# A change to a kernel

A Trainium2 kernel in raw Bass. Each change is traced through the code before it is run; then its result is given, and at the end why.

## The inputs

From the reference program:

~~~python
D_MODEL = 2048
BATCH = 1
SEQ = 256
DEPTH = 1
N_MIXERS = 4
GROUP_WIDTH = D_MODEL // N_MIXERS
N_HEADS_GLA = 4
N_HEADS_GDN = 4
N_POOL_GROUPS = 4
N_HEADS_FOX = 4
HEAD_DIM = GROUP_WIDTH // 4
GLA_KEY_DIM = HEAD_DIM // 2
GLA_GATE_RANK = 16
GLA_GATE_TAU = 16.0
GDN_CONV = 4
POOL_WINDOWS = (2, 4, 8, 16)
POOL_GROUP_DIM = GROUP_WIDTH // N_POOL_GROUPS
CHUNK = 64
FOX_BLOCK = 128
D_FF = 256 * int(math.ceil(8 * D_MODEL / 3 / 256))
FFN_CONV = 3
EPS = 1e-6
IN_SPLITS = (
    N_HEADS_GLA * GLA_KEY_DIM,
    N_HEADS_GLA * GLA_KEY_DIM,
    GROUP_WIDTH,
    GROUP_WIDTH,
    GLA_GATE_RANK,
    3 * GROUP_WIDTH,
    GROUP_WIDTH,
    N_HEADS_GDN,
    N_HEADS_GDN,
    GROUP_WIDTH,
    GROUP_WIDTH,
    GROUP_WIDTH,
    GROUP_WIDTH,
    N_HEADS_FOX,
)
IN_WIDTH = sum(IN_SPLITS)
SPLIT_IDX = tuple(sum(IN_SPLITS[:i + 1]) for i in range(len(IN_SPLITS) - 1))
HEAD_DIM_2 = 64
NSA_HEADS = 16
NSA_KV_HEADS = 2
NSA_HPG = NSA_HEADS // NSA_KV_HEADS
NEG = -1e30
def setup_inputs(seed=0):
    out = dict(first_inputs(seed))
    for name, value in second_inputs(seed + 1).items():
        if name != "x":
            out[name + "_2"] = value
    return out
def setup_inputs(seed=0):
    import zlib
    import numpy as np
    out = dict(_drawn_inputs(seed))
    spreads = {}
    factors = {'gla_w_lr': 3.4,
     'gla_b_lr': 8.0,
     'gla_norm': 4.491,
     'gdn_a_log': 6.163,
     'gdn_norm': 5.134,
     'pool_scale': 3.726,
     'fox_f_bias': 116.848,
     'ffn_conv_b': 8.0,
     'attn_norm_2': 7.218,
     'cmp_pos_k_2': 8.0,
     'sinks_2': 38.136,
     'ffn_norm_2': 41.7,
     'final_norm_2': 22.082,
     'cmp_pos_v_2': 8.0}
    for name, (base, spread) in spreads.items():
        noise = np.random.default_rng([zlib.crc32(name.encode()), seed]).standard_normal(out[name].shape)
        drawn = base * np.exp(spread * noise) if base else spread * noise
        out[name] = jnp.asarray(drawn.astype(out[name].dtype))
    for name, factor in factors.items():
        out[name] = (out[name] * factor).astype(out[name].dtype)
    return out
~~~

## The kernel

This version passes the check below. Parts that the changes do not touch are left out, as marked.

~~~python
from contextlib import ExitStack
import concourse.bass as bass
import numpy as np
from concourse import mybir
ALU = mybir.AluOpType
ACT = mybir.ActivationFunctionType
F32 = mybir.dt.float32
I32 = mybir.dt.int32
U32 = mybir.dt.uint32
X_AXIS = mybir.AxisListType.X
P = 128
T = 256
NT = T // P
D = 2048
KT = D // P
NB = 512
SLOTS = 4
KS = KT // SLOTS
# ... lines 19 to 26 left out
POOL_U, FOX_Q, FOX_K, FOX_V, FOX_F, W1 = 3608, 4120, 4632, 5144, 5656, 5660
QA, KC, VC, KSL, VSL, KW, VW, GATE, QB, KB, VB, W2 = 0, 1024, 1152, 1280, 1408, 1536, 1664, 1792, 1840, 2864, 2992, 3120
NCMP = 15
# ... lines 30 to 36 stand in the diff
VEC = {
    "norm_mix": (0, 0, 16), "norm_ffn": (0, 16, 16), "attn_norm": (0, 32, 16), "ffn_norm2": (0, 48, 16),
    "gdn_conv": (0, 64, 48), "gla_b": (0, 112, 2), "gla_norm": (0, 114, 1), "gdn_norm": (0, 115, 1), "pool_scale": (0, 116, 4),
    "conv01": (1, 0, 88), "pos_k": (1, 88, 16), "pos_v": (1, 104, 16),
    "conv2": (2, 0, 44), "conv_b": (2, 44, 44), "b_mod1": (2, 88, 32),
    "b_mod2": (3, 0, 32),
# ... lines 43 to 45 left out
def tables():
# ... lines 47 to 52 left out
    cols["ones"] = np.ones((P, P))
# ... lines 54 to 74 left out
    hot = np.zeros((P, 384))
    for m in range(256):
        hot[bucket[m], m] = 1
# ... lines 78 to 85 left out
    at, off = {}, 0
    for name, c in cols.items():
        at[name] = (off, c.shape[1])
        off += c.shape[1]
    return at, np.concatenate([np.asarray(c, np.float32) for c in cols.values()], axis=1)
TAB_AT, TAB = tables()
# ... lines 92 to 107 left out
        self.eng, self.at, self.own, self.n, self.turn = eng, at, own, {}, None
    def __call__(self, ins, name=None, wait=True):
# ... lines 110 to 116 left out
        self.per, self.turn, self.before = per, i, dict(self.n)
# ... lines 118 to 123 left out
def build(nc, a, out, scratch, dbg):
    ctx = ExitStack()
    sb = lambda n, s, d=F32: ctx.enter_context(nc.sbuf_tensor(n, s, d))
    sems = {}
    def sem(name):
        name = STEP_OF[name][0] if name in STEP_OF else name
        if name not in sems:
            sems[name] = ctx.enter_context(nc.semaphore(name))
        return sems[name]
    def at(name, n):
        return sem(name), n + STEP_OF[name][1] if name in STEP_OF else n
    tab = sb("tab", [P, TAB.shape[1]])
    tb = lambda name, w=None: tab[:, TAB_AT[name][0]:TAB_AT[name][0] + (w or TAB_AT[name][1])]
    ident = tb("ident")
    ones = tb("ones")
    vrows = sb("vrows", [P, 4, P])
    vcols = sb("vcols", [P, 4, P])
    vc = lambda name, k=0, n=1: vcols[:, VEC[name][0], VEC[name][1] + k:VEC[name][1] + k + n]
    small = sb("small", [P, 4 + 4 + 4 + 16])
    x = sb("x", [P, NT, D])
    ring = sb("ring", [P, SLOTS, KS, NB])
    hT = sb("hT", [P, KT, T])
# ... lines 146 to 150 left out
    mod_col = sb("mod_col", [P, 64])
    stat = sb("stat", [P, 32])
    arena = sb("arena", [P, 12800])
    ps = ctx.enter_context(nc.psum_tensor("ps", [P, 8, NB], F32))
    flat_proj = proj[:].rearrange("p t n -> p (t n)")
    def carve(base, sizes):
        views, off = {}, 0
        for name, shape in sizes.items():
            n = int(np.prod(shape))
            v = base[:, off:off + n]
            if len(shape) == 2:
                v = v.rearrange("p (a b) -> p a b", b=shape[1])
            elif len(shape) == 3:
                v = v.rearrange("p (a b c) -> p a b c", b=shape[1], c=shape[2])
            views[name] = v
            off += n
        assert off <= base.shape[1], (off, base.shape)
        return views
    fox = carve(arena[:], {
        "q": (4, T), "k": (4, T), "z": (1, 8), "e": (1, 8), "l": (1, 8), "cum": (1, 8), "decay": (4, 384), "logit": (4, 384),
        "max": (1, 8), "sum": (1, 8), "rec": (1, 8), "pT": (4, 384)})
    pool = carve(hT[:].rearrange("p k t -> p (k t)"), {"u": (4, T + 16), "w": (4, T + 16), "w2": (4, T + 16), "pw": (4, P), "w_lr": (1, T)})
    act_store = flat_proj[:, 0:44 * T].rearrange("p (k t) -> p k t", t=T)
    w1v = {n: a[n].rearrange("(k p) n -> p k n", p=P) for n in ("w_in", "w_out", "ffn_w_gate", "ffn_w_up", "w_in_2", "w_out_2", "peer_wq_2")}
# ... lines 175 to 180 stand in the diff
    w_lr = pool["w_lr"][0:16, 0, :]
    gla = carve(arena[:], {
# ... lines 183 to 192 left out
    gdn = carve(arena[:], {
        "in": (12, 260), "conv": (12, T), "gate": (4, T), "sq": (8, T), "beta": (1, 8), "z": (1, 8), "e": (1, 8), "l": (1, 8), "u1": (1, 8),
        "g": (1, 8), "cum": (1, 8), "ecum": (1, 8), "fac": (2, 8), "decay": (1, 4), "state": (4, P), "new": (4, P), "u": (8, P)})
    gdn |= carve(flat_proj, {"rows": (8, P), "erows": (8, P), "dT": (8, P), "LT": (8, P), "off": (8, P), "inv": (8, P), "invT": (8, P),
                             "X": (8, P), "attnT": (8, P), "wT": (8, P), "kb": (4, T)})
    gdn |= carve(hT[:].rearrange("p k t -> p (k t)"), {"k_end": (2, 8, P), "k_w": (8, P), "v_b": (8, P)})
    ffn = carve(arena[:], {"y": (1, NB), "y2": (2, NB), "gate": (4, T), "act": (2, 4, T)})
    p2 = flat_proj[:, 0:NT * W2].rearrange("p (t n) -> p t n", t=NT)
    DOWN = FF // P // SLOTS
# ... lines 202 to 205 left out
    hyb = carve(arena[:], {"bias": (32, T), "v": (3, 4, 192), "p": (2, 2, T), "pT": (2, 4, P)})
    hyb |= carve(hT[:].rearrange("p k t -> p (k t)"), {"xk": (4, T), "kT": (6, T), "q": (2, 2, T), "hid": (2, 30), "kc": (2, 15)})
    hyb |= carve(flat_proj[:, NT * W2:], {"w1": (2, 16, P), "v_cmp": (2, 192), "q_in": (2, NT, P)})
    hst = carve(vrows[:].rearrange("p a b -> p (a b)"), {
# ... lines 210 to 213 left out
    bias_rows = arena[0:32, 4 * 3 * MB:4 * 3 * MB + 384]
    KCOL = (KSL, KW, KB)
    VCOL = (VSL, VW, VB)
    HEADS, TOP = 8, 16
# ... lines 218 to 228 stand in the diff
    at_u, pick_u = peer["at_u"].bitcast(U32), peer["pick_u"].bitcast(U32)
# ... lines 230 to 236 stand in the diff
        def load(name, dst, src):
            sp.dma_start(dst, src).then_inc(sem(name), 16)
# ... lines 239 to 242 left out
        def slot_load(view, u, s, first, cols, w, turn=0):
            if not first:
                sp.wait_ge(*at("unit_used", turn + (u + s - SLOTS + 1)))
            sp.dma_start(ring[:, s, :, 0:w], view[:, KS * s:KS * (s + 1), cols]).then_inc(sem(f"slot{s}"), 16)
        for name, (tile, r0, n) in VEC.items():
            src = {"norm_mix": "norm_mix", "norm_ffn": "norm_ffn", "attn_norm": "attn_norm_2", "ffn_norm2": "ffn_norm_2",
                   "gdn_conv": "gdn_conv", "gla_b": "gla_b_lr", "gla_norm": "gla_norm", "gdn_norm": "gdn_norm",
                   "pool_scale": "pool_scale", "conv01": "ffn_conv_w", "pos_k": "cmp_pos_k_2", "pos_v": "cmp_pos_v_2",
                   "conv2": "ffn_conv_w", "conv_b": "ffn_conv_b", "b_mod1": "b_mod", "b_mod2": "b_mod"}[name]
            skip = {"conv2": 88, "b_mod2": 48}.get(name, 0)
# ... lines 253 to 260 left out
        def stream(view, blk, n, tail, first=0):
            with sp.Fori(first, n) as i:
                for s in range(SLOTS):
                    slot_load(view, blk * SLOTS, s, False, bass.ds(i * NB, NB), NB, i * SLOTS)
            if tail:
                for s in range(SLOTS):
                    slot_load(view, (blk + n) * SLOTS, s, False, slice(n * NB, n * NB + tail), tail)
# ... lines 268 to 271 left out
        sp.wait_ge(*at("unit_used", SLOTS * BLK["out1"]))
# ... lines 273 to 282 left out
        with sp.Fori(0, 11) as i:
            for m, name in enumerate(("ffn_w_gate", "ffn_w_up")):
                for s in range(SLOTS):
                    slot_load(w1v[name], (BLK["up"] + m) * SLOTS, s, False, bass.ds(i * NB, NB), NB, i * (2 * SLOTS))
        wd = a["ffn_w_down"].rearrange("(j s p) n -> p j s n", s=SLOTS, p=P)
        with sp.Fori(0, DOWN) as i:
            for s in range(SLOTS):
                sp.wait_ge(*at("unit_used", i * SLOTS + (BLK["down"] * SLOTS + s - SLOTS + 1)))
                sp.dma_start(ring[:, s, :, :], wd[:, bass.ds(i, 1), s, :].rearrange("p o (k n) -> p (o k) n", n=NB)).then_inc(sem(f"slot{s}"), 16)
# ... lines 292 to 299 left out
        load("bias_in", hyb["bias"], bass.AP(scratch.tensor, 0, [[1, P], [384, 32], [1, T]]))
        stream(w1v["w_in_2"], BLK["in2"], 6, W2 - 6 * NB)
# ... lines 302 to 308 stand in the diff
        sp.wait_ge(*at("out_saved", 32))
    @block.gpsimd
    def _(pool_eng):
        def mod_load(cols, j):
            pool_eng.dma_start(mod["ring"][:, j % 4], w_mod[:, 2 * j:2 * j + 2, cols]).then_inc(sem(f"mod_slot{j % 4}"), 16)
        for j in range(4):
            mod_load(slice(0, MB), j)
        pool_eng.memset(gates[:], 0.0).then_inc(sem("gates_zero"), 1)
        for j in range(4, MOD_UNITS):
            pool_eng.wait_ge(*at("mod_used", j - 3))
            mod_load(slice(0, MB), j)
        with pool_eng.Fori(1, 12) as i:
            for j in range(MOD_UNITS):
                pool_eng.wait_ge(*at("mod_used", i * MOD_UNITS + (j - 3)))
                pool_eng.sem_inc(sem("pool_turn"), 1)
                mod_load(bass.ds(i * MB, MB), j)
        plink = Chain(pool_eng, at, "pool_chain")
        pool_eng.wait_ge(*at("unit_used", SLOTS * BLK["out1"]))
# ... lines 327 to 332 left out
        pool_eng.wait_ge(g0, n0)
# ... lines 334 to 337 left out
        inv = tb("pool_inv").rearrange("p (g n) -> p g n", n=16)
        for g, win in enumerate(WINS):
            src = (pw, pw2)[g % 2]
            plink(pool_eng.tensor_tensor(src[:, g, 16:32], src[:, g, 16:32], inv[:, g, :], ALU.mult))
            plink(pool_eng.tensor_scalar(src[:, g, 32:N], src[:, g, 32:N], 1.0 / win, None, ALU.mult))
            plink(pool_eng.tensor_tensor(src[:, g, 16:N], src[:, g, 16:N], pu[:, g, 16:N], ALU.subtract), "pool_delta")
        for n in range(16):
# ... lines 345 to 347 left out
            pool_eng.wait_ge(*at("pair_k", n + 1))
            qv = gla["q"][:, g, :].rearrange("p (c t) -> p c t", c=4)[:, :, t0:CH].unsqueeze(2).to_broadcast([P, 4, 8, CH - t0])
            plink(pool_eng.tensor_tensor(d, d, qv, ALU.mult), "pair_q", wait=False)
        for phase, table in enumerate((a["peer_u_2"], a["peer_v_2"])):
            for t in range(NT):
                pool_eng.wait_ge(*at("experts", t + 1))
                base = PICKS * (NT * phase + t)
                with pool_eng.Fori(0, PICKS // (2 * ROWS)) as i:
                    for half in range(2):
                        pool_eng.wait_ge(*at("row_used", i * (2 * ROWS) + (base + ROWS * half + 1)))
                        pool_eng.tensor_copy(expert_now[:, half, :], expert[:, t, bass.ds(i * (2 * ROWS) + ROWS * half, ROWS)]).then_inc(sem("experts_now"), 1)
                        for s in range(ROWS):
                            if s == 0:
                                pool_eng.wait_ge(*at("experts_now", i * 2 + (base // ROWS + half + 1)))
                            pool_eng.wait_ge(*at("row_used", i * (2 * ROWS) + (base + ROWS * half + s + 1)))
                            pool_eng.sem_inc(sem("pool_turn"), 1)
                            pool_eng.indirect_dma_start(row_slots[s], None, table, bass.IndirectOffsetOnAxis(expert_now[:, half, s:s + 1], 0))\
                                    .then_inc(sem(f"row{s}"), 16)
    @block.scalar
    def _(act):
        link = Chain(act, at, "act_chain")
# ... lines 369 to 372 left out
        act.copy(vcols[:, 0:3, 0:120], turned[:, 0:3, 0:120]).then_inc(sem("vcols"), 1)
        act.copy(vcols[:, 3, 0:32], turned[:, 3, 0:32]).then_inc(sem("vcols"), 1)
# ... lines 375 to 384 left out
        def norm_cols(n, scale, shift):
            for g in range(0, 8, 2):
                act.wait_ge(*at("hT_turned", n * 8 + g + 1))
                for k in range(2):
                    f = 2 * g + k
                    ins = act.activation(hT[:, f, :], ps[:, g % 4, T * k:T * (k + 1)], ACT.Identity, scale=scale[:, f:f + 1],
                                         bias=shift[:, f:f + 1] if shift is not None else 0.0)
                ins.then_inc(sem("hT_act"), 1)
        def evac(blk, n, dst, tail, tiles=1):
            def one(turn, cols, b, w):
                act.wait_ge(*at("unit_used", turn + SLOTS * (blk + b + 1)))
                pair = 2 * (b % 2)
                act.copy(dst[:, 0:tiles, cols], ps[:, pair:pair + tiles, 0:w]).then_inc(sem("evac_act"), 1)
# ... lines 398 to 406 left out
        act.wait_ge(*at("mod_cols", 1))
# ... lines 408 to 428 left out
        for h in range(4):
            act.wait_ge(*at("fox_pT", h + 1))
            act.copy(fox["pT"][:, h, :], ps[:, 5 + h % 2, 0:384]).then_inc(sem("fox_pT_out"), 1)
# ... lines 432 to 445 left out
        for b in range(2):
            act.wait_ge(*at("ke_turned", b + 1))
            act.copy(gla["ke_tok"][0:CH, 4 * b:4 * b + 4, :], ps[0:CH, 5 + b, :].rearrange("p (n d) -> p n d", d=P)).then_inc(sem("ke_tok"), 1)
        for n in range(16):
# ... lines 450 to 452 left out
            if n % 3 == 2 and n < 12:
                act.wait_ge(*at("gate_sum", n // 3 + 1))
                act.copy(gate_pairs[:, n // 3], ps[:, 6:8, :]).then_inc(sem("gate_out"), 1)
# ... lines 456 to 501 left out
        act.copy(flat("inv")[:, NB:2 * NB], ps[:, 5, :]).then_inc(sem("inv_out"), 1)
        for lv in range(1, len(LEVELS)):
            act.wait_ge(*at("inv_x", lv))
            act.copy(flat("X")[:, 0:NB], ps[:, 4, :])
            act.copy(flat("X")[:, NB:2 * NB], ps[:, 5, :]).then_inc(sem("inv_x_out"), 1)
        act.wait_ge(*at("gdn_w", 1))
        act.copy(flat("wT")[:, 0:NB], ps[:, 6, :])
        act.copy(flat("wT")[:, NB:2 * NB], ps[:, 7, :]).then_inc(sem("gdn_w_out"), 1)
        head_norm(1, gdn["sq"].rearrange("p a b -> p (a b)")[:, 0:1024])
        def residual_evac(blk, ev):
            for i in range(4):
                act.wait_ge(*at("unit_used", SLOTS * (blk + i + 1)))
                if i or ev > 12:
                    act.wait_ge(*at("added", ev // 23 * 4 + i))
                act.copy(ffn["y"][:, 0, :], ps[:, 2 * (i % 2), :]).then_inc(sem("evac_act"), 1)
# ... lines 517 to 522 left out
        with act.Fori(0, 11) as i:
            act.wait_ge(*at("unit_used", i * 8 + SLOTS * (BLK["up"] + 1)))
            act.wait_ge(*at("up_free", i + 1))
            for f in range(4):
                act.activation(ffn["gate"][:, f, :], ps[:, f, 0:T], ACT.Identity, scale=vcols[:, 2, bass.ds(i * 4 + f, 1)],
                               bias=vcols[:, 2, bass.ds(i * 4 + (44 + f), 1)]).then_inc(sem("conv_tap2"), 1)
# ... lines 529 to 531 left out
        for j in range(2):
            act.copy(ffn["act"][:, j], act_store[:, 4 * j:4 * j + 4, :]).then_inc(sem("staged"), 1)
        with act.Fori(2, DOWN - 1, 2) as i:
            for par in range(2):
                act.wait_ge(*at("unit_used", i * SLOTS + SLOTS * (BLK["down"] - 1 + par)))
                act.copy(ffn["act"][:, par], act_store[:, bass.ds(i * 4 + 4 * par, 4), :]).then_inc(sem("staged"), 1)
        act.wait_ge(*at("unit_used", SLOTS * (BLK["down"] + DOWN - 2)))
        act.copy(ffn["act"][:, 0], act_store[:, 4 * (DOWN - 1):4 * DOWN, :]).then_inc(sem("staged"), 1)
# ... lines 540 to 545 left out
        act.wait_ge(*at("evac_vec", EVB["out2"] + 2))
        act.wait_ge(*at("evac_act", EVB["out2"] + 2))
# ... lines 548 to 550 left out
        for m in range(2):
            act.wait_ge(*at("cmp_hid", m + 1))
            act.wait_ge(*at("cmp_hb", m + 1))
            act.activation(hyb["hid"][:, m, :], ps[:, 2 + m, 0:30], ACT.Gelu_apprx_tanh, bias=hst["hb"][:, 0, m:m + 1]).then_inc(sem("cmp_gelu"), 1)
# ... lines 555 to 565 left out
        def turned_out(i, g, u):
# ... lines 567 to 570 left out
            act.copy(hyb["pT"][0:r, u % 2, 0:n, :], ps[0:r, 4 + u % 2, 0:P * n].rearrange("p (a b) -> p a b", b=P)).then_inc(sem("att_pT"), 1)
        act.wait_ge(*at("q_zero", 1))
        for g in range(2):
            with act.Fori(0, 4) as i:
# ... lines 575 to 583 left out
                    turned_out(i, g, u)
        residual_evac(BLK["out2"], EVB["out2"])
        act.wait_ge(*at("x_done", 4))
# ... lines 587 to 599 stand in the diff
            act.activation(best, best, ACT.Exp).then_inc(sem("best_exp"), 1)
        for t in range(NT):
            act.wait_ge(*at("h_done", t + 1))
            act.activation(peer["h"][:, t, :], peer["h"][:, t, :], ACT.Gelu_apprx_tanh).then_inc(sem("h_gelu"), 1)
# ... lines 604 to 606 left out
    def _(pe):
        pe.wait_ge(*at("tab_in", 32))
        pe.wait_ge(*at("rows_in", 16 * len(VEC)))
        for j, n in enumerate(VROWS):
            ins = pe.transpose(ps[:, 7, P * j:P * j + n], vrows[0:n, j, :], ident[0:n, 0:n])
        ins.then_inc(sem("vec_T"), 1)
# ... lines 613 to 620 stand in the diff
        def norm_turn(n):
            pe.wait_ge(*at("xs_vec", n + 1))
# ... lines 623 to 633 left out
        def project(lhs, blk, ev, n, tail, by_vec=True):
            def one(i, step, b, w):
# ... lines 636 to 638 left out
                for s in range(SLOTS):
                    pe.wait_ge(sem(f"slot{s}"), i * (16 * step) + 16 * (blk + b + 1))
# ... lines 641 to 644 left out
                    ins.then_inc(sem("unit_used"), 1)
            with pe.Fori(0, n // 2) as i:
# ... lines 647 to 653 left out
        project(hT, BLK["in1"], EVB["in1"], 11, W1 - 11 * NB, by_vec=False)
# ... lines 655 to 662 left out
            ins.then_inc(sem("turned"), 1)
        pe.wait_ge(*at("evac_act", EVB["out1"] + 2))
# ... lines 665 to 671 stand in the diff
        pe.matmul(ps[:, 4, 4:8], ones, lf[:, 0:4], start=False, stop=True, skip_group_check=True).then_inc(sem("fox_cum"), 1)
        pe.wait_ge(*at("fox_cum_out", 1))
        for h in range(4):
            for t in range(NT):
                ins = pe.transpose(ps[:, 5 + h // 2, (NT * (h % 2) + t) * P:(NT * (h % 2) + t + 1) * P],
                                   fox["cum"][:, 0, 4 * t + h:4 * t + h + 1].to_broadcast([P, P]), ident)
# ... lines 678 to 690 stand in the diff
            if h >= 2:
                pe.wait_ge(*at("fox_out", h - 1))
            v = [proj[:, t, FOX_V + P * h:FOX_V + P * (h + 1)] for t in range(NT)]
            pT = fox["pT"][:, h, :]
            pe.matmul(ps[:, bank, 0:P], v[0], pT[:, 0:P], start=True, stop=True)
            pe.matmul(ps[:, bank, P:T], v[0], pT[:, P:2 * P], start=True, stop=False)
            pe.matmul(ps[:, bank, P:T], v[1], pT[:, 2 * P:3 * P], start=False, stop=True).then_inc(sem("fox_o"), 1)
# ... lines 698 to 709 left out
        pe.wait_ge(*at("fox_pT_out", 4))
        for g in range(4):
# ... lines 712 to 717 stand in the diff
        pe.wait_ge(*at("mixer_w_in", 32))
        pe.wait_ge(*at("fox_out", 4))
# ... lines 720 to 787 left out
        pe.matmul(ps[:, 0, 0:8], tb("tri_chunk"), gsm("g"), start=True, stop=True).then_inc(sem("gdn_cum"), 1)
# ... lines 789 to 870 left out
        with pe.Fori(0, 11) as i:
            for m, free in enumerate(("gate_free", "up_free")):
                pe.wait_ge(sem(free), i + 1)
                for s in range(SLOTS):
                    pe.wait_ge(sem(f"slot{s}"), i * 32 + 16 * (BLK["up"] + m + 1))
# ... lines 876 to 879 left out
                    ins.then_inc(sem("unit_used"), 1)
        pe.wait_ge(*at("gate_free", 12))
        pe.wait_ge(*at("up_free", 12))
        def down_group(i, j, par, start, stop):
            pe.wait_ge(*at("staged", i + (j + 1)))
            for s in range(SLOTS):
                pe.wait_ge(sem(f"slot{s}"), i * 16 + 16 * (BLK["down"] + j + 1))
# ... lines 887 to 890 left out
                ins.then_inc(sem("unit_used"), 1)
# ... lines 892 to 900 left out
        pe.wait_ge(*at("evac_act", EVB["out2"] + 2))
        pe.wait_ge(*at("evac_vec", EVB["out2"] + 2))
        pe.wait_ge(*at("kv_twice", 1))
        for i, bank in enumerate((0, 1, 4, 5, 6)):
# ... lines 905 to 924 left out
        def score(i, g, u):
# ... lines 926 to 930 left out
            for h in range(2):
                head = bass.ds(i * 2 + (8 * g + h + (16 if br == "ban" else 0)), 1)
                if br == "cmp":
                    n = (7, 15)[t]
                    keys, cols = hyb["kc"][:, g, 0:n], slice(off + 31, T, 16)
                else:
                    n = P * (t + 1)
                    keys, cols = hyb["kT"][:, 2 * ("slc", "win", "ban").index(br) + g, 0:n], slice(off, off + n)
# ... lines 939 to 969 left out
        for g in range(2):
            with pe.Fori(0, 4) as i:
# ... lines 972 to 976 left out
                score(i, g, 0)
                score(i, g, 1)
                score(i, g, 2)
                for u in range(NU):
                    turn_p(i, g, u)
                    if u + 3 < NU:
                        score(i, g, u + 3)
# ... lines 984 to 987 left out
        project(yT, BLK["out2"], EVB["out2"], 4, 0)
        pe.wait_ge(*at("x_done", 4))
        norm_turn(3)
        pe.wait_ge(*at("keys_in", 16))
# ... lines 992 to 1011 stand in the diff
    @block.vector
    def _(vec):
        link = Chain(vec, at, "vec_chain")
        vec.memset(stat[:, 14:15], 0.0).then_inc(sem("evac_vec"), 2 + EVB["out1"])
        vec.memset(stat[:, 15:16], 0.0).then_inc(sem("evac_act"), 2)
        def norm(n, scaled=True):
            vec.wait_ge(*at("squares", 2 * n + 2))
            vec.tensor_scalar(stat[:, 2:4], stat[:, 0:2], 1.0 / D, EPS, ALU.mult, ALU.add).then_inc(sem("mean_sq"), 1)
# ... lines 1020 to 1024 left out
        def norm_cols(n, scale, shift):
            for g in range(1, 8, 2):
                vec.wait_ge(*at("hT_turned", n * 8 + g + 1))
                for k in range(2):
                    f = 2 * g + k
                    bank = ps[:, g % 4, T * k:T * (k + 1)]
# ... lines 1031 to 1035 left out
        def evac(blk, n, dst, tail):
            def one(turn, cols, b, w):
                vec.wait_ge(*at("unit_used", turn + SLOTS * (blk + b + 1)))
# ... lines 1039 to 1046 left out
        acc = mod["acc"].rearrange("p a b -> p (a b)")
        flat_gates = gates[:].rearrange("p g n -> p (g n)")
        vec.wait_ge(*at("cond", 1))
        def mod_blocks(first, n, dst, off, fresh):
            with vec.Fori(0, n) as i:
                link.begin(i, vec_chain=MOD_UNITS, mod_used=MOD_UNITS)
                to = dst[:, bass.ds(i * MB + off, MB)]
                for j in range(MOD_UNITS):
                    vec.wait_ge(*at(f"mod_slot{j % 4}", i * 32 + 16 * (2 * first + j // 4 + 1)))
                    for r in range(2):
                        w, c = mod["ring"][:, j % 4, r], c_col[:, 2 * j + r:2 * j + r + 1]
                        if fresh and j == r == 0:
                            ins = vec.tensor_scalar(to, w, c, None, ALU.mult)
                        else:
                            ins = vec.scalar_tensor_tensor(out=to, in0=w, scalar=c, in1=to, op0=ALU.mult, op1=ALU.add)
                        link(ins, "mod_used" if r else None)
# ... lines 1063 to 1069 stand in the diff
        vec.wait_ge(*at("bias_rows_ps", 1))
        link(vec.tensor_tensor(bias_rows, ps[0:32, 6, 0:384], tb("bias_neg")[0:32, :], ALU.add), "bias_rows")
        norm(0)
        mod_blocks(2, 2, acc, 2 * MB, True)
        vec.wait_ge(*at("vcols", 2))
        mod_finish(0, vc("b_mod1", 0, 32), vc("norm_mix", 0, 16))
        norm_cols(0, mod_col[:, 16:32], mod_col[:, 0:16])
        vec.wait_ge(*at("gate_bias_in", 32))
        mod_blocks(4, 2, flat_gates, 0, False)
        mod_blocks(6, 4, acc, 0, True)
        mod_blocks(10, 2, flat_gates, D, False)
        vec.wait_ge(*at("small_in", 64))
        vec.wait_ge(*at("evac_act", EVB["out1"] + 2))
# ... lines 1083 to 1087 left out
        link(vec.tensor_tensor(z2, proj[:, :, FOX_F:FOX_F + 4], small[:, 0:4].unsqueeze(1).to_broadcast([P, NT, 4]), ALU.add))
        link(vec.scalar_tensor_tensor(out=fox["e"], in0=fox["z"], scalar=-1.0, in1=fox["z"], op0=ALU.mult, op1=ALU.max), "abs_z")
        for j in range(2):
            vec_turn(vec.tensor_copy(fox["k"][:, 2 * j:2 * j + 2, :], taken(FOX_T + 2 + j).rearrange("p (h t) -> p h t", h=2)))
# ... lines 1092 to 1098 stand in the diff
        link(vec.tensor_copy(fox["cum"][:, 0, :], ps[:, 4, 0:8]), "fox_cum_out")
        vec.wait_ge(*at("fox_rows", 1))
        neg2 = tb("neg_tri").unsqueeze(1).to_broadcast([P, 2, P])
        for b in range(2):
            rows = ps[:, 5 + b, :].rearrange("p (h t k) -> p h t k", h=2, t=2)
            hh = slice(2 * b, 2 * b + 2)
            vec.tensor_tensor(fox["decay"][:, hh, 0:P], rows[:, :, 0, :], neg2, ALU.add)
            vec.tensor_copy(fox["decay"][:, hh, P:2 * P], rows[:, :, 0, :])
            link(vec.tensor_tensor(fox["decay"][:, hh, 2 * P:3 * P], rows[:, :, 1, :], neg2, ALU.add))
        for h in range(4):
            bank = (4, 7)[h % 2]
            vec.wait_ge(*at("fox_score", h + 1))
            for t in range(NT):
                r = slice((0, P)[t], (P, 3 * P)[t])
                ins = vec.scalar_tensor_tensor(out=fox["logit"][:, h, r], in0=ps[:, bank, r], scalar=fox["cum"][:, 0, 4 * t + h:4 * t + h + 1],
                                               in1=fox["decay"][:, h, r], op0=ALU.add, op1=ALU.subtract)
            link(ins, "fox_logit")
        fm = fox["max"][:, 0, :]
# ... lines 1117 to 1122 stand in the diff
            r = slice((0, P)[t], (P, 3 * P)[t])
            rec = fox["rec"][:, 0, 4 * t:4 * t + 4].unsqueeze(2).to_broadcast([P, 4, P * (t + 1)])
            link(vec.tensor_tensor(fox["logit"][:, :, r], fox["logit"][:, :, r], rec, ALU.mult), "fox_p")
# ... lines 1126 to 1133 left out
        for g in range(2):
            ins = vec.tensor_scalar(gla["z"][:, g, :], ps[:, 4, T * g:T * (g + 1)], vc("gla_b", g), None, ALU.add)
        link(ins, "gla_z_out")
        link(vec.scalar_tensor_tensor(out=gla["e"], in0=gla["z"], scalar=-1.0, in1=gla["z"], op0=ALU.mult, op1=ALU.max), "abs_z")
        vec.wait_ge(*at("ln_z", 2))
        link(vec.scalar_tensor_tensor(out=gla["z"], in0=gla["z"], scalar=0.0, in1=gla["e"], op0=ALU.min, op1=ALU.subtract))
        for g in range(2):
            ins = vec.tensor_tensor_scan(gla["b"][:, g, :], tb("scan_reset"), gla["z"][:, g, :], 0.0, ALU.mult, ALU.add)
# ... lines 1142 to 1177 left out
        for c in range(3):
            vec.wait_ge(*at("gla_dstate", c + 1))
            for h in range(4):
                g, r = h // 2, slice(CH * (h % 2), CH * (h % 2) + CH)
                st, ds = gla["state"][r, g, :], ps[r, 4, T * g + P * (h % 2):T * g + P * (h % 2 + 1)]
# ... lines 1183 to 1207 left out
        link(vec.scalar_tensor_tensor(out=gdn["e"], in0=gdn["z"], scalar=-1.0, in1=gdn["z"], op0=ALU.mult, op1=ALU.max), "abs_z")
# ... lines 1209 to 1217 left out
        link(vec.scalar_tensor_tensor(out=gdn["z"], in0=gdn["z"], scalar=0.0, in1=gdn["g"], op0=ALU.max, op1=ALU.add))
        vec.wait_ge(*at("gdn_alog", 1))
        link(vec.scalar_tensor_tensor(out=by_tile(gsm("g")), in0=by_tile(gsm("z")), scalar=-1.0,
                                      in1=gdn["decay"].to_broadcast([P, NT, 4]), op0=ALU.mult, op1=ALU.mult), "gdn_g")
# ... lines 1222 to 1236 left out
        link(vec.scalar_tensor_tensor(out=q4, in0=q4, scalar=HD ** -0.5, in1=gdn["sq"][:, 0:4, :], op0=ALU.mult, op1=ALU.mult), "qk_norm")
# ... lines 1238 to 1292 left out
        for c in range(4):
# ... lines 1294 to 1297 left out
            if c < 3:
                vec.wait_ge(*at("gdn_dstate", c + 1))
                vec.wait_ge(*at("gdn_o", c + 1))
                for h in range(4):
                    st, ds = gdn["state"][:, h, :], ps[:, 5, P * h:P * (h + 1)]
# ... lines 1303 to 1312 left out
        def residual_add(blk, ev, gate):
            for i in range(4):
                r = slice(NB * i, NB * (i + 1))
                vec.wait_ge(*at("unit_used", SLOTS * (blk + i + 1)))
# ... lines 1317 to 1333 left out
        with vec.Fori(0, 11) as i:
# ... lines 1335 to 1345 left out
            vec.wait_ge(*at("unit_used", i * 8 + SLOTS * (BLK["up"] + 2)))
            link(vec.tensor_tensor(act_store[:, bass.ds(i * 4, 4), :], ffn["gate"], ps[:, 4:8, 0:T], ALU.mult), "up_free", wait=False)
        link.end(11)
        vec.wait_ge(*at("unit_used", SLOTS * (BLK["down"] + DOWN)))
# ... lines 1350 to 1366 left out
        vec.wait_ge(*at("evac_act", EVB["out2"] + 2))
        vec.wait_ge(*at("evac_vec", EVB["out2"] + 2))
# ... lines 1369 to 1408 left out
        def weigh(i, g, u):
# ... lines 1410 to 1420 left out
            link(vec.tensor_tensor(p, p, s.unsqueeze(2).to_broadcast([P, 2, n]), ALU.mult), "att_p", wait=False)
# ... lines 1422 to 1449 left out
        link(vec.tensor_copy(peer["keysT"], ps[:, 4, 0:2 * P].rearrange("p (s n) -> p s n", s=2)), "keys_out")
        def top16(n, scores, values, places):
            for half in range(2):
                r = slice(8 * half, 8 * half + 8)
                for c in range(n):
                    ins = vec.max(out=values(c)[:, r], in_=scores(c))
                link(ins)
                for c in range(n):
                    ins = vec.max_index(out=places(c)[:, r], in_max=values(c)[:, r], in_values=scores(c))
                link(ins)
                if half == 0:
                    for c in range(n):
                        ins = vec.match_replace(out=scores(c), in_to_replace=values(c)[:, r], in_values=scores(c), imm_value=-3.0e38)
                    link(ins)
# ... lines 1464 to 1475 stand in the diff
            link(vec.tensor_tensor(sums, val[:, :, 0, :].unsqueeze(3).to_broadcast(wide), val[:, :, 1, :].unsqueeze(2).to_broadcast(wide), ALU.add))
# ... lines 1477 to 1494 stand in the diff
            many = [P, HEADS, TOP]
            link(vec.tensor_tensor(weight, best, best[:, :, 0:1].to_broadcast(many), ALU.subtract))
            link(vec.tensor_copy(best, weight), "best_shift")
            vec.wait_ge(*at("best_exp", t + 1))
            total = peer["total"][:, 0, HEADS * t:HEADS * (t + 1)]
            link(vec.tensor_reduce(total, best, X_AXIS, ALU.add))
            link(vec.reciprocal(total, total))
            link(vec.tensor_tensor(weight, best, total.unsqueeze(2).to_broadcast(many), ALU.mult))
        def arrived(i, base, s):
            vec.wait_ge(*at(f"row{s % ROWS}", i * 32 + 16 * (base // ROWS + s // ROWS + 1)))
        for s in range(ROWS):
            link(vec.memset(stat[:, 25:26], 0.0), "row_used")
        def dot_rows(i, t):
            for s in range(16):
                arrived(i, PICKS * t, s)
                slot = row_slots[s % ROWS]
                link(vec.tensor_tensor_reduce(slot, slot, xs[:, t], 1.0, 0.0, ALU.mult, ALU.add, peer["h16"][:, 0, s:s + 1]), "row_used", wait=(s == 15))
            link(vec.tensor_copy(peer["h"][:, t, bass.ds(i * 16, 16)], peer["h16"][:, 0, :]))
        vec.wait_ge(*at("score_out", 4))
# ... lines 1514 to 1524 stand in the diff
                add_sides(1)
                choose_sums(1, range(0, 4))
# ... lines 1527 to 1533 left out
        with vec.Fori(0, PICKS // 16) as i:
            link.begin(i, vec_chain=1, row_used=16)
            dot_rows(i, 1)
        link.end(PICKS // 16)
        link(vec.memset(stat[:, 27:28], 0.0), "h_done")
        for t in range(NT):
            vec.wait_ge(*at("h_gelu", t + 1))
            link(vec.tensor_tensor(peer["weight"][:, t, :], peer["weight"][:, t, :], peer["h"][:, t, :], ALU.mult))
            with vec.Fori(0, PICKS // 16) as i:
# ... lines 1543 to 1545 left out
                    link(vec.scalar_tensor_tensor(out=x[:, t], in0=row_slots[s % ROWS], scalar=peer["weight"][:, t, bass.ds(i * 16 + s, 1)], in1=x[:, t],
                                                  op0=ALU.mult, op1=ALU.add), "row_used")
# ... lines 1548 to 1577 left out
~~~

## The check

Each version is built for the chip and then run in the instruction-level simulator with its race detector on. The run must end, and the outputs must be finite and agree with the reference within bounds. A version can fail by a data race, a semaphore race, a deadlock, NaN or inf, wrong values, a read of memory that it has not written, or a refusal by the build. The simulator fills memory that was never written with NaN and refuses most reads of bytes that still belong to an earlier tile.

## Change 1, to the kernel above

~~~diff
--- before.py
+++ after.py
@@ -30,7 +30,7 @@
 WINS = (2, 4, 8, 16)
 BLK = {}
 _b = 0
-for _n, _c in (("in1", 12), ("out1", 4), ("up", 22), ("down", 11), ("in2", 7), ("out2", 4), ("wq", 4)):
+for _n, _c in (("in1", 12), ("out1", 4), ("up", 22), ("down", 11), ("in2", 7), ("out2", 4), ("wq", 8)):
     BLK[_n] = _b
     _b += _c
 EVB = {"in1": 0, "out1": 12, "in2": 16, "out2": 23}
@@ -175,6 +175,7 @@
     w_mod = a["w_mod"].rearrange("(p k) n -> p k n", k=KT)
     MB = 1024
     mod = carve(arena[:], {"ring": (4, 2, MB), "acc": (4, MB)})
+    MOD_BANK = (7, 3)
     MOD_UNITS = KT // 2
     pair_buf = lambda n: (gla["pair"][:, 0], gla["pair"][:, 1], hT[:].rearrange("p k t -> p (k t)"))[n % 3][:, 0:32 * (CH - 8 * (n % 8))]
     gate_pairs = gates[:].rearrange("p g (q b n) -> p (g q) b n", b=2, n=NB)
@@ -218,11 +219,10 @@
     PICKS = HEADS * TOP
     SIDES = 2 * HEADS
     peer = carve(arena[:], {"q": (SIDES, T), "score": (2, SIDES, P), "sum": (2, SIDES // 2, 256)})
-    peer |= carve(arena[:], {"hot": (PICKS, TOP)})
-    peer |= carve(hT[:].rearrange("p k t -> p (k t)"), {
-        "val": (2 * SIDES, TOP), "at_f": (2 * SIDES, TOP), "hi_f": (2, PICKS), "lo_f": (2, PICKS), "e1": (2, PICKS), "e2": (2, PICKS), "total": (1, 2 * HEADS)})
+    choice = [carve(base, {"hot": (PICKS, TOP), "val": (SIDES, TOP), "at_f": (SIDES, TOP), "hi_f": (1, PICKS), "lo_f": (1, PICKS), "e1": (1, PICKS), "e2": (1, PICKS)})
+              for base in (flat_proj, arena[:])]
     spare = flat_proj[:, 4 * D:]
-    peer |= carve(spare, {"best": (2 * HEADS, TOP), "h": (2, PICKS), "weight": (2, PICKS), "keys": (2, P), "keysT": (2, P), "h16": (1, 16),
+    peer |= carve(spare, {"best": (2 * HEADS, TOP), "h": (2, PICKS), "weight": (2, PICKS), "keys": (2, P), "keysT": (2, P), "h16": (1, 16), "total": (1, 2 * HEADS),
                           "at_u": (2 * SIDES, TOP), "pick_u": (2 * HEADS, TOP), "expert": (2, PICKS), "now": (2, 8)})
     row_slots = [ring[:, s].rearrange("p k n -> p (k n)") for s in range(4)] + [flat_proj[:, D * s:D * (s + 1)] for s in range(4)]
     ROWS = len(row_slots)
@@ -230,7 +230,6 @@
     part_u = carve(hst["w2"].rearrange("p a b -> p (a b)"), {"x": (1, PICKS)})["x"][:, 0, :].bitcast(U32)
     expert = peer["expert"].bitcast(I32)
     expert_now = peer["now"].bitcast(I32)
-    WQ_END = SLOTS * (BLK["wq"] + 4)
     block = ctx.enter_context(nc.Block())
     @block.sync
     def _(sp):
@@ -302,7 +301,8 @@
         sp.wait_ge(*at("x_done", 3))
         load("norm_in", gates[:, 0, :], a["ffn_norm_2"].partition_broadcast(P))
         stream(w1v["w_out_2"], BLK["out2"], 4, 0)
-        stream(w1v["peer_wq_2"], BLK["wq"], 4, 0)
+        for t in range(NT):
+            stream(w1v["peer_wq_2"], BLK["wq"] + 4 * t, 4, 0)
         for t in range(NT):
             sp.wait_ge(*at("out_row", t + 1))
             sp.dma_start(out[0, P * t:P * (t + 1), :], x[:, t]).then_inc(sem("out_saved"), 16)
@@ -587,13 +587,13 @@
         act.dma_start(peer["keys"], a["peer_subkeys_2"].rearrange("s n d -> n s d")).then_inc(sem("keys_in"), 16)
         norm(4)
         norm_cols(3, vc("ffn_norm2", 0, 16), None)
-        with act.Fori(0, 4) as i:
-            act.wait_ge(*at("unit_used", i * SLOTS + SLOTS * (BLK["wq"] + 1)))
-            act.copy(peer["q"][:, bass.ds(i * 4, 4), :], ps[:, 0:4, 0:T]).then_inc(sem("wq_out"), 1)
         for t in range(NT):
+            with act.Fori(0, 4) as i:
+                act.wait_ge(*at("unit_used", i * SLOTS + SLOTS * (BLK["wq"] + 4 * t + 1)))
+                act.copy(peer["q"][:, bass.ds(i * 4, 4), P * t:P * (t + 1)], ps[:, 0:4, 0:P]).then_inc(sem("wq_out"), 1)
             for b in range(4):
                 act.wait_ge(*at("keys_scored", t * 4 + b + 1))
-                act.copy(peer["score"][:, t, 4 * b:4 * b + 4, :], ps[:, (4 - 4 * t) + b, :].rearrange("p (a b) -> p a b", b=P)).then_inc(sem("score_out"), 1)
+                act.copy(peer["score"][:, t, 4 * b:4 * b + 4, :], ps[:, 4 + b, :].rearrange("p (a b) -> p a b", b=P)).then_inc(sem("score_out"), 1)
         for t in range(NT):
             act.wait_ge(*at("best_shift", t + 1))
             best = peer["best"][:, HEADS * t:HEADS * (t + 1), :]
@@ -613,8 +613,9 @@
         pe.matmul(ps[0:32, 6, 0:384], rel[:], tb("bucket")[0:32, :], start=True, stop=True).then_inc(sem("bias_rows_ps"), 1)
         def mod_sums(n):
             pe.wait_ge(*at("mod_used", (4, 12)[n] * MOD_UNITS))
+            bank = MOD_BANK[n]
             for j in range(32):
-                ins = pe.matmul(ps[:, 7, j:j + 1], mod["acc"].rearrange("p a b -> p (a b)")[:, P * j:P * (j + 1)], ones[:, 0:1], start=True, stop=True)
+                ins = pe.matmul(ps[:, bank, j:j + 1], mod["acc"].rearrange("p a b -> p (a b)")[:, P * j:P * (j + 1)], ones[:, 0:1], start=True, stop=True)
             ins.then_inc(sem("mod_sum"), 1)
         pe.wait_ge(*at("vcols", 2))
         mod_sums(0)
@@ -665,7 +666,6 @@
         pe.wait_ge(*at("evac_vec", EVB["out1"] + 2))
         for g in range(FOX_T, GLA_T):
             turn(g)
-        mod_sums(1)
         pe.wait_ge(*at("fox_lf", 1))
         lf = fox["z"][:, 0, :]
         pe.matmul(ps[:, 4, 0:8], tb("tri"), lf, start=True, stop=False, skip_group_check=True)
@@ -678,13 +678,13 @@
         ins.then_inc(sem("fox_rows"), 1)
         for g in range(FOX_T, POOL_T):
             pe.wait_ge(*turn_taken(g))
-        pe.wait_ge(*at("mod_cols", 2))
         for h in range(4):
             bank = (4, 7)[h % 2]
             if h >= 2:
                 pe.wait_ge(*at("fox_logit", h - 1))
             pe.matmul(ps[:, bank, 0:P], fox["q"][:, h, 0:P], fox["k"][:, h, 0:P], start=True, stop=True)
             pe.matmul(ps[:, bank, P:3 * P], fox["q"][:, h, P:T], fox["k"][:, h, :], start=True, stop=True).then_inc(sem("fox_score"), 1)
+        mod_sums(1)
         def fox_values(h):
             bank = (4, 7)[h % 2]
             pe.wait_ge(*at("fox_pT_out", h + 1))
@@ -712,6 +712,7 @@
             src = (pool["w"], pool["w2"])[g % 2]
             ins = pe.matmul(ps[:, 5 + g // 2, T * (g % 2):T * (g % 2 + 1)], pool["pw"][:, g, :], src[:, g, 16:T + 16], start=True, stop=True)
         ins.then_inc(sem("pool_y"), 1)
+        pe.wait_ge(*at("mod_cols", 2))
         for g in range(GLA_T, GDN_T):
             turn(g)
         pe.wait_ge(*turn_taken(GLA_T + 4))
@@ -992,20 +993,23 @@
         for s in range(2):
             ins = pe.transpose(ps[:, 4, P * s:P * (s + 1)], peer["keys"][:, s, :], ident)
         ins.then_inc(sem("keys_turned"), 1)
-        with pe.Fori(0, 4) as i:
-            pe.wait_ge(*at("wq_out", i + 1))
-            for s in range(SLOTS):
-                pe.wait_ge(sem(f"slot{s}"), i * 16 + 16 * (BLK["wq"] + 1))
-                for k in range(KS):
-                    for f in range(4):
-                        ins = pe.matmul(ps[:, f, 0:T], ring[:, s, k, P * f:P * (f + 1)], hT[:, KS * s + k, :],
-                                        start=(s == 0 and k == 0), stop=(s == SLOTS - 1 and k == KS - 1))
-                ins.then_inc(sem("unit_used"), 1)
-        pe.wait_ge(*at("wq_out", 5))
-        pe.wait_ge(*at("keys_out", 1))
         for t in range(NT):
+            with pe.Fori(0, 4) as i:
+                pe.wait_ge(*at("wq_out", i + (4 * t + 1)))
+                for s in range(SLOTS):
+                    pe.wait_ge(sem(f"slot{s}"), i * 16 + 16 * (BLK["wq"] + 4 * t + 1))
+                    for k in range(KS):
+                        for f in range(4):
+                            ins = pe.matmul(ps[:, f, 0:P], ring[:, s, k, P * f:P * (f + 1)], hT[:, KS * s + k, P * t:P * (t + 1)],
+                                            start=(s == 0 and k == 0), stop=(s == SLOTS - 1 and k == KS - 1))
+                    ins.then_inc(sem("unit_used"), 1)
+            pe.wait_ge(*at("wq_out", 4 * t + 5))
+            if t == 0:
+                pe.wait_ge(*at("keys_out", 1))
+            else:
+                pe.wait_ge(*at("score_out", 4))
             for c in range(SIDES):
-                ins = pe.matmul(ps[:, 4 - 4 * t + c // 4, P * (c % 4):P * (c % 4 + 1)], peer["q"][:, c, P * t:P * (t + 1)], peer["keysT"][:, c % 2, :],
+                ins = pe.matmul(ps[:, 4 + c // 4, P * (c % 4):P * (c % 4 + 1)], peer["q"][:, c, P * t:P * (t + 1)], peer["keysT"][:, c % 2, :],
                                 start=True, stop=True)
                 if c % 4 == 3:
                     ins.then_inc(sem("keys_scored"), 1)
@@ -1063,7 +1067,7 @@
             link.end(n)
         def mod_finish(n, bias, weight):
             vec.wait_ge(*at("mod_sum", n + 1))
-            link(vec.tensor_tensor(mod_col[:, 32 * n:32 * n + 32], ps[:, 7, 0:32], bias, ALU.add))
+            link(vec.tensor_tensor(mod_col[:, 32 * n:32 * n + 32], ps[:, MOD_BANK[n], 0:32], bias, ALU.add))
             scale = mod_col[:, 32 * n + 16:32 * n + 32]
             link(vec.scalar_tensor_tensor(out=scale, in0=scale, scalar=1.0, in1=weight, op0=ALU.add, op1=ALU.mult), "mod_cols")
         mod_blocks(0, 2, acc, 0, True)
@@ -1092,7 +1096,6 @@
         vec.wait_ge(*at("pool_zero", 3))
         for j in range(2):
             vec_turn(vec.tensor_copy(pool["u"][:, 2 * j:2 * j + 2, 16:T + 16], taken(POOL_T + j).rearrange("p (h t) -> p h t", h=2)))
-        mod_finish(1, vc("b_mod2", 0, 32), vc("norm_ffn", 0, 16))
         vec.wait_ge(*at("ln_z", 1))
         link(vec.scalar_tensor_tensor(out=fox["z"], in0=fox["z"], scalar=0.0, in1=fox["l"], op0=ALU.min, op1=ALU.subtract), "fox_lf")
         vec.wait_ge(*at("fox_cum", 1))
@@ -1117,6 +1120,7 @@
         vec.tensor_reduce(fm[:, 0:4], fox["logit"][:, :, 0:P], X_AXIS, ALU.max)
         link(vec.tensor_reduce(fm[:, 4:8], fox["logit"][:, :, P:3 * P], X_AXIS, ALU.max))
         link(vec.tensor_scalar(fm, fm, -1.0, None, ALU.mult), "fox_max")
+        mod_finish(1, vc("b_mod2", 0, 32), vc("norm_ffn", 0, 16))
         vec.wait_ge(*at("fox_exp", 8))
         link(vec.reciprocal(fox["rec"], fox["sum"]))
         for t in range(NT):
@@ -1464,12 +1468,12 @@
         side = lambda t, c: SIDES * t + c
         head = lambda t, h: HEADS * t + h
         def choose_sides(t, cs):
-            top16(len(cs), lambda n: peer["score"][:, t, cs[n], :], lambda n: peer["val"][:, side(t, cs[n]), :], lambda n: at_u[:, side(t, cs[n]), :])
+            top16(len(cs), lambda n: peer["score"][:, t, cs[n], :], lambda n: choice[t]["val"][:, cs[n], :], lambda n: at_u[:, side(t, cs[n]), :])
         def halves(name, t):
-            return peer[name][:, SIDES * t:SIDES * (t + 1), :].rearrange("p (h s) n -> p h s n", s=2)
+            return choice[t][name].rearrange("p (h s) n -> p h s n", s=2)
         def add_sides(t):
             mine = slice(SIDES * t, SIDES * (t + 1))
-            link(vec.tensor_copy(peer["at_f"][:, mine, :], at_u[:, mine, :]))
+            link(vec.tensor_copy(choice[t]["at_f"], at_u[:, mine, :]))
             val = halves("val", t)
             wide = [P, HEADS, TOP, TOP]
             sums = peer["sum"][:, t].rearrange("p h (i j) -> p h i j", i=TOP)
@@ -1477,18 +1481,19 @@
         def choose_sums(t, hs):
             top16(len(hs), lambda n: peer["sum"][:, t, hs[n], :], lambda n: peer["best"][:, head(t, hs[n]), :], lambda n: pick_u[:, head(t, hs[n]), :])
         def name_experts(t):
+            mine = choice[t]
             place = halves("at_f", t)
             picks = pick_u[:, HEADS * t:HEADS * (t + 1), :].rearrange("p h k -> p (h k)")
-            hot = peer["hot"].rearrange("p (h k) i -> p h k i", h=HEADS)
+            hot = mine["hot"].rearrange("p (h k) i -> p h k i", h=HEADS)
             for s, (op, arg, f, e) in enumerate(((ALU.logical_shift_right, 4, "hi_f", "e1"), (ALU.bitwise_and, 15, "lo_f", "e2"))):
                 link(vec.tensor_scalar(part_u, picks, arg, None, op))
-                link(vec.tensor_copy(peer[f][:, t, :], part_u))
+                link(vec.tensor_copy(mine[f][:, 0, :], part_u))
                 full = [P, PICKS, TOP]
-                link(vec.tensor_tensor(peer["hot"], peer[f][:, t, :].unsqueeze(2).to_broadcast(full), tb("iota16").unsqueeze(1).to_broadcast(full), ALU.is_equal))
+                link(vec.tensor_tensor(mine["hot"], mine[f][:, 0, :].unsqueeze(2).to_broadcast(full), tb("iota16").unsqueeze(1).to_broadcast(full), ALU.is_equal))
                 link(vec.tensor_tensor(hot, hot, place[:, :, s, :].unsqueeze(2).to_broadcast([P, HEADS, TOP, TOP]), ALU.mult))
-                link(vec.tensor_reduce(peer[e][:, t, :], peer["hot"], X_AXIS, ALU.add))
-            link(vec.scalar_tensor_tensor(out=peer["e1"][:, t, :], in0=peer["e1"][:, t, :], scalar=float(P), in1=peer["e2"][:, t, :], op0=ALU.mult, op1=ALU.add))
-            link(vec.tensor_copy(expert[:, t, :], peer["e1"][:, t, :]), "experts")
+                link(vec.tensor_reduce(mine[e][:, 0, :], mine["hot"], X_AXIS, ALU.add))
+            link(vec.scalar_tensor_tensor(out=mine["e1"][:, 0, :], in0=mine["e1"][:, 0, :], scalar=float(P), in1=mine["e2"][:, 0, :], op0=ALU.mult, op1=ALU.add))
+            link(vec.tensor_copy(expert[:, t, :], mine["e1"][:, 0, :]), "experts")
         def pick_weights(t):
             best = peer["best"][:, HEADS * t:HEADS * (t + 1), :]
             weight = peer["weight"][:, t, :].rearrange("p (h k) -> p h k", h=HEADS)
@@ -1514,11 +1519,12 @@
         choose_sides(0, range(SIDES))
         add_sides(0)
         choose_sums(0, range(HEADS))
-        vec.wait_ge(*at("score_out", 8))
         name_experts(0)
         pick_weights(0)
         for i in range(PICKS // 16):
             dot_rows(i, 0)
+            if i == 0:
+                vec.wait_ge(*at("score_out", 8))
             if i < 4:
                 choose_sides(1, range(4 * i, 4 * i + 4))
             elif i == 4:
~~~

### Trace

1. The diff, in order.
- BLK "wq": 4 to 8 blocks, last in the list.
- `MOD_BANK = (7, 3)`: the second modulation sum moves to PSUM bank 3.
- `peer`: "hot" and the choice scratch leave arena and hT for `choice[0]` in flat_proj and `choice[1]` in arena; "total" goes to `spare`.
- `WQ_END` is deleted.
- sync: the wq stream runs twice, at blocks BLK["wq"] and BLK["wq"]+4.
- ACT: q copies run per token tile, 128 columns; scores always leave banks 4 to 7.
- PE: `mod_sums` uses the chosen bank; `mod_sums(1)` moves behind the fox scores; the mod_cols wait moves ahead of the GLA turns; wq projection and key scores run per t.
- Vector: `mod_finish(1)` moves behind fox_max; choice buffers are renamed; the wait for score_out 8 moves from before `name_experts(0)` to after `dot_rows(0, 0)`.

2. Counts of the wq stream. Let B = BLK["wq"]. For t=0, block i, slot s, sync waits unit_used at 4i + 4B + s - 3, the release of the same slot one block earlier. For t=1, i=0, the base is 4(B+4), so it waits 4B+16+s-3: block 3 of pass 0 released slot s. The last trip waits 4B+28+s-3. PE waits slot s at 16i + 16(B+4t+1): 16(B+1), 16(B+4), 16(B+5), 16(B+8). The loads keep these counts, one 16 each. No block follows wq, so other bases stay put. These counts agree.

3. PSUM of the wq passes. Does PE overwrite banks 0 to 3 before ACT reads them? PE waits wq_out at i + 4t + 1: 1 to 4, then 5 to 8. The starting increment is outside the printed lines, but the old code used the same 1 to 5. ACT adds 4 per pass, so wait 5 ahead of pass 1 and wait 9 ahead of the second scores mean all copies are done. Scores of t=1 reuse banks 4 to 7 behind `pe.wait_ge(*at("score_out", 4))`, which counts ACT's four copies of t=0. For t=0 keys_out closes bank 4. Closed.

4. The moved `mod_sums(1)`. It reads `acc` at arena 8192 to 12288. The fox carve totals 2·1024 + 40 + 2·1536 + 24 + 1536 = 6720 floats, below 8192, so fox does not touch it. Bank 3: could a pool turn still be read there? PE earlier waited fox_lf 1, and on Vector that follows the copies of `taken(POOL_T + j)`; the fox turns are waited through turn_taken. `mod_finish` waits mod_sum 2, and PE reaches that after needing fox_logit 2 for h=3, which Vector gives earlier. No cycle. PE then waits mod_cols 2 before the GLA turns. The layout of gla and possible early writers into acc's bytes are in omitted lines; nothing printed offends.

5. The new scratch. Each `choice` is 2048 + 256 + 256 + 4·128 = 3072 floats. `choice[0]` is flat_proj 0 to 3072, inside row_slots[4] and row_slots[5] (4·D = 8192 floats). Do gathers for t=0 land on it too soon? Pool waits "experts" 1, attached to the last `tensor_copy`, which reads e1; the chain puts hot, at_f and val reads before it, and `pick_weights(0)` touches only best, weight and total. Closed. `choice[1]` is arena 0 to 3072, over `q` (0 to 4096); its first write is `choose_sides(1, ...)`, after score_out 8, so the last PE read of q is over. Scores start at 4096 and sums at 8192, so both are clear.

6. Spare: 256·5 + 16 + 16 + 512 + 256 + 256 + 16 = 2352 floats from 8192, ending at 10544; proj has 2·5660 = 11320 if its row is W1. It fits. hT is no longer overwritten while pass 1 still needs it.

7. Who else uses the ring? `row_slots = [ring[:, s]... for s in range(4)] + ...`, so rows 0 to 3 are the four weight slots. In the old order Vector waited score_out 8 before `name_experts(0)`, and that meant the whole wq projection had been read from the ring before "experts" reached 1. Now Vector goes: score_out 4, choose_sides(0), add_sides(0), choose_sums(0), name_experts(0), which raises experts to 1. What does score_out 4 prove? ACT's four copies of t=0, hence PE's scores of t=0, hence pass 0's q. It proves nothing about pass 1.

8. Pool's path for t=0, phase 0: `wait_ge(*at("experts", 1))`; row_used at 1, 2, ... 8, met by the eight memsets `link(vec.memset(stat[:, 25:26], 0.0), "row_used")` issued before any choice; experts_now 1, from Pool itself; then `indirect_dma_start(row_slots[s], ...)`. For s = 0 to 3 this writes ring slots 0 to 3, 2048 floats each. Neither unit_used nor wq_out nor score_out 8 is awaited in this loop, which is printed whole.

9. Meanwhile sync issues `sp.dma_start(ring[:, s, :, 0:w], ...)` for blocks B+4 to B+7 on unit_used alone, and PE reads `ring[:, s, k, P * f:P * (f + 1)]` on slot{s} alone. Could another edge order them? ACT's order puts score_out 4 before pass 1's copies, and PE's puts the t=0 scores before pass 1's matmuls: both run from t=0 into pass 1, none from pass 1's end to experts 1. The DMA queues give none either: the Trainium skill's DMA page states that two DMAs are not ordered by queue or engine, and that a wait on the completion semaphore is the available order. Here the gather waits on neither slot{s} nor unit_used.

10. The score_out 8 wait behind `dot_rows(0, 0)` comes after 16 rows have already been consumed, so it arrives after both the first gathers and the reuse of slots 0 to 3. The gathers and pass 1 are concurrent: write against write with the weight loads, write against read with PE. Vector's `tensor_tensor_reduce(slot, slot, ...)` also writes the same ring bytes.

11. Is there a deadlock instead? Apart from what Vector gives before `choose_sides(0)`, such as keys_out 1, pass 1 depends on sync, ACT and PE only; Vector's late wait for score_out 8 is met without Vector's further help. No cycle. Whether values also break depends on timing.

12. `WQ_END` has no printed remaining use; an omitted one cannot be judged. Weighing: the ring overlap is present on every schedule as an unordered pair, and the detector needs only the missing order. Wrong values would be a later consequence. The forecast is a data race on the ring between row gathers for token tile 0 and the second wq pass.

Verdict before the run: it fails with a data race (chance of passing: 4 in 100).

### Result

The version failed with a data race.

~~~text
RaceCondition: Single-core race (core 0)
WRITE(ring) without proper synchronization with prior op READ(ring) which is PE instruction #4560, but this WRITE is only synchronized with PE instructions through #4367. The current op is SDMA packets on SWDGE queue 0 (qPoolDynamic) engines 0,1,2,3,4,5,6,7,8,9,10,11,12,13,14,15 (#96 on engine 0).
Prior Instruction I-4388 :  PE Matmult wait:S[slot0]>=R[PE_tmp_4385] out=[dt.float32@ps_set:[[4096, 128], [1, 128]]] in=[dt.float32@hT_set+128:[[4096, 128], [1, 128]], dt.float32@ring_set:[[8192, 128], [1, 128]]] start_tensor_calc=True stop_tensor_calc=False tile_size=(128, 128) tile_position=(0, 0) 
Current Instruction I-668 :  PL DMACopy out=[dt.float32@ring_set:[[8192, 128], [1, 2048]]] in=[dt.float32@in_peer_u_2_set:[[2048, 16384], [1, 2048]], dt.int32@proj_set+10528:[[11320, 128], [1, 1]], R[Pool_last_index_666]] queue=qPoolDynamic mode=Copy oob_is_err=True cce_op=AluOpType.bypass single_packet=False ant_dge_precooked=False  update:S[load0]+=16
~~~

## Trying a fix

Step 8 found this. The WRITE is Pool's gather from peer_u_2 into ring slot 0; its index at proj_set+10528 is `expert_now`. The READ, PE #4560, is a matmul of pass 1 (hT_set+128). Pool is synchronized with PE only through #4367, as step 7's score_out 4 argument predicts.

~~~diff
--- before.py
+++ after.py
@@ -349,4 +349,5 @@
             qv = gla["q"][:, g, :].rearrange("p (c t) -> p c t", c=4)[:, :, t0:CH].unsqueeze(2).to_broadcast([P, 4, 8, CH - t0])
             plink(pool_eng.tensor_tensor(d, d, qv, ALU.mult), "pair_q", wait=False)
+        pool_eng.wait_ge(*at("unit_used", SLOTS * (BLK["wq"] + 8)))
         for phase, table in enumerate((a["peer_u_2"], a["peer_v_2"])):
             for t in range(NT):
~~~

The last slot of block BLK["wq"]+7 raises unit_used to SLOTS * (BLK["wq"] + 8), after every slot load was awaited and read. All gathers then follow pass 1, and Vector's row writes follow the gathers. Beyond what Vector gives before `choose_sides(0)`, such as keys_out 1, pass 1 needs only sync, ACT and PE, so no cycle arises, and `choose_sides(0)` to `name_experts(0)` may still overlap it. The remaining risk is a hidden conflict in the moved scratch or a left-out line. Chance of passing: 88 in 100.

The patched version passed the check.

The run confirms that the wait on unit_used orders the gathers behind pass 1, and the race is gone; the patched version was not run on a chip. The patch cures the fault and keeps the split projection. It gives up any overlap of pass 1 with the t=0 gathers, those into flat_proj included. Moving Vector's score_out 8 wait back ahead of `name_experts(0)` would also mend it, but would hold `name_experts(0)` behind pass 1.

## Why change 1 failed

The rule comes from the code: a gather may overwrite a ring slot only when a chain of waits places it after the last matmul that reads the slot. Before the change, "experts" 1 carried that order: `vec.wait_ge(*at("score_out", 8))` stood ahead of `name_experts(0)`, and even score_out 4 came after the one projection. On a chip the gather can overwrite weights that pass 1 has yet to read, since no semaphore orders the DMA after PE; this was not run on a chip.

The trace in hindsight. Steps 7 to 9 decided it, and they hold. One false count: step 4, "2·1024 + 40 + 2·1536 + 24 + 1536 = 6720"; z, e, l and cum are four rows of 8, so 32, and the total is 6712, still below 8192. The message settles step 6's row width, 11320, and its `proj_set+10528` matches "now", the last entry carved from spare. Steps 4 and 12 left the omitted lines open; the patched version passed with `WQ_END` still deleted. The message names neither the weight loads nor Vector's writes of step 10. The wait in the patched version covers both, as PE's count comes after the loads and Vector's row writes come after the gathers.

To carry over. When a wait is moved later on one engine while a loop over a shared buffer is split in two, check what that wait protected for other engines, here the ring rows that Pool gathers into once "experts" rises.
